# A change to a kernel

A Trainium2 kernel in raw Bass. Each change is traced through the code before it is run; then its result is given, and at the end why.

## The inputs

From the reference program:

~~~python
D_MODEL = 1024
BATCH = 1
SEQ = 2048
DEPTH = 1
DEC_BATCH = 8
DEC_SEQ = 4
PAST_LEN = 4096
PAGE_SIZE = 128
HEAD_DIM = 64
W_ATTN = D_MODEL // 2
N_HEADS_A = W_ATTN // HEAD_DIM
W_RG = D_MODEL - W_ATTN
N_RG_BLOCKS = 8
RG_BLOCK = W_RG // N_RG_BLOCKS
CONV_WIDTH = 4
RG_C = 8.0
Q_BLOCK = 128
N_GROUPS = 4
EXPERTS_PER_GROUP = 8
N_EXPERTS = N_GROUPS * EXPERTS_PER_GROUP
TOP_K = 2
D_EXPERT = D_MODEL // 2
EXPERT_BLOCK = 128
RMS_EPS = 1e-6
D_IN = 3 * W_ATTN + 2 * W_RG
SB_BIAS_NEAR = -2.0
SB_BIAS_FAR = -9.0
kernel_name = 'hymba_stickbreak_rglru_hmoe_step'
~~~

The reference program's inputs, by name, type and shape:

~~~text
x_prompt: float32 [1, 2048, 1024]
x_sample: float32 [8, 4, 1024]
cache_k: float32 [1, 320, 128, 8, 64]
cache_v: float32 [1, 320, 128, 8, 64]
state_conv: float32 [1, 8, 3, 512]
state_h: float32 [1, 8, 512]
page_table: int32 [8, 32]
c_prompt: float32 [1, 1024]
c_sample: float32 [8, 1024]
w_ada: float32 [1, 1024, 6144]
b_ada: float32 [1, 6144]
norm_mix: float32 [1, 1024]
norm_ffn: float32 [1, 1024]
w_in: float32 [1, 1024, 2560]
sb_bias: float32 [1, 8]
norm_attn: float32 [1, 8, 64]
conv_w: float32 [1, 4, 512]
conv_b: float32 [1, 512]
rg_wa: float32 [1, 8, 64, 64]
rg_ba: float32 [1, 512]
rg_wx: float32 [1, 8, 64, 64]
rg_bx: float32 [1, 512]
rg_lambda: float32 [1, 512]
norm_rg: float32 [1, 512]
w_out: float32 [1, 1024, 1024]
w_group: float32 [1, 1024, 4]
b_group: float32 [1, 4]
w_router: float32 [1, 1024, 32]
b_router: float32 [1, 32]
w1: float32 [1, 32, 1024, 512]
w3: float32 [1, 32, 1024, 512]
w2: float32 [1, 32, 512, 1024]
final_norm: float32 [1024]
~~~

## The kernel

This version passes the check below. Parts that the changes do not touch are left out, as marked.

~~~python
import math
from contextlib import ExitStack
import numpy as np
import concourse.bass as bass
from concourse import mybir
F32 = mybir.dt.float32
BF16 = mybir.dt.bfloat16
I32 = mybir.dt.int32
U32 = mybir.dt.uint32
ALU = mybir.AluOpType
ACT = mybir.ActivationFunctionType
AX_X = mybir.AxisListType.X
P = 128
# ... lines 14 to 16 left out
BS, TS = 8, 4
NS = BS * TS
NTOK = SEQ + NS
PAST, PAGE = 4096, 128
NPAGES = PAST // PAGE
NPHYS = 320
H, DH = 8, 64
WA = H * DH
WR = D - WA
FC = WR // P
CONV = 4
RGC = 8.0
NG, EPG = 4, 8
NE = NG * EPG
# ... lines 31 to 33 left out
STRIPS = 4
Q = P // STRIPS
UNITS = G // Q
# ... lines 37 to 43 left out
GRP = 512
NGRP = SEQ // GRP
TPG = GRP // P
NT = SEQ // P
# ... lines 48 to 52 left out
for _name, _rows in (("b_ada", 16), ("norm_mix", KC), ("conv_w", CONV * FC), ("conv_b", FC), ("rg_ba", FC),
                     ("rg_bx", FC), ("rg_lambda", FC), ("norm_rg", FC), ("norm_attn", FC)):
    VEC_ROWS[_name] = (_n, _rows)
# ... lines 56 to 61 stand in the diff
class Kit:
    def __init__(self, nc, stack, clears=True):
        self.nc, self.stack, self.sems = nc, stack, []
        if clears:
            stack.callback(self.clear)
    def sb(self, name, shape, dt=F32):
        return self.stack.enter_context(self.nc.sbuf_tensor(name, shape, dt))
    def ps(self, name, shape, dt=F32):
        return self.stack.enter_context(self.nc.psum_tensor(name, shape, dt))
    def sem(self, name):
        self.sems.append(self.nc.alloc_semaphore(name=name))
        return self.sems[-1]
# ... lines 74 to 82 left out
def modulation_phase(nc, io, keep, sems):
    with ExitStack() as stack:
# ... lines 85 to 106 left out
        ident, ones, cT = keep["ident"], keep["ones"], keep["cT"]
# ... lines 108 to 111 left out
        with nc.Block() as block:
            @block.sync
            def _(sp):
# ... lines 115 to 124 left out
            def _(pool):
# ... lines 126 to 141 left out
            def _(act):
                for name, (row, rows) in VEC_ROWS.items():
                    src = io[name][0]
                    if name in ("conv_w", "norm_attn"):
                        src = src.rearrange("j n -> (j n)")
# ... lines 147 to 173 left out
            def _(pe):
# ... lines 175 to 202 left out
            def _(dve):
# ... lines 204 to 269 left out
NJ = len(JOBS)
def emptied(n, engine):
    return sum(e == engine for _, e in JOBS[:n + 1])
def projection_phase(nc, io, keep, sems):
    with ExitStack() as stack:
        k = Kit(nc, stack)
        x_t, ssq, rstd = keep["x_t"], keep["ssq"], keep["rstd"]
        xnT, xr, xc, ra, ig, yb = (keep[n] for n in ("xnT", "xr", "xc", "ra", "ig", "yb"))
# ... lines 278 to 286 left out
        bank = [k.ps(f"bank{i}", [P, 512]) for i in range(8)]
# ... lines 288 to 290 left out
            k.sem(f"p2_{n}") for n in ("xc", "ga", "th", "m2", "m", "sig", "gp", "gy", "rg", "rq", "rt", "sum", "rgn"))
        st_q, st_v, st_k, st_kT, st_rg, s_stored = (
            k.sem(f"p2_st_{n}") for n in ("q", "v", "k", "kT", "rg", "all"))
        ident, ones, vecT, modT, w_in = (keep[n] for n in ("ident", "ones", "vecT", "modT", "w_in"))
# ... lines 295 to 309 left out
        rows = lambda name: io[name][0, 0].rearrange("(g j p) h d -> g p j (h d)", j=TPG, p=P)
        cols = lambda ap: ap.rearrange("(f p) (g t) -> g p f t", p=P, t=GRP)
        qT_d, kT_d, rgT_d = cols(io["qT_d"]), cols(io["kT_d"]), cols(io["rgT_d"])
        v_d, k_d = rows("v_prompt"), rows("k_prompt")
        with nc.Block() as block:
            @block.sync
            def _(sp):
# ... lines 317 to 354 left out
            def _(pe):
                for g in range(NGRP):
                    def free_bank(name):
                        n = g * NJ + JOB[name]
                        if n >= 8:
                            of, m = divmod(n - 8, NJ)
# ... lines 361 to 364 left out
                    for c in range(KC):
                        ps = free_bank(f"xT{c}")
# ... lines 367 to 369 left out
                    def product(name, parts):
                        ps = free_bank(name)
# ... lines 372 to 376 left out
                    for part in ("xr", "yb", "q"):
                        pe.wait_ge(sems[f"w_{part}"], 16)
                        for f in range(FC):
                            of = wcol[part] + f * P
# ... lines 381 to 385 left out
                    for part in ("v", "k"):
                        pe.wait_ge(sems[f"w_{part}"], 16)
                        of = wcol[part]
# ... lines 389 to 400 left out
            def _(act):
# ... lines 402 to 454 left out
            def _(dve):
# ... lines 456 to 525 left out
            def _(pool):
# ... lines 527 to 535 left out
def sample_projection_phase(nc, io, keep, sems):
    with ExitStack() as stack:
        k = Kit(nc, stack)
        xnT = keep["xnT_s"]
        proj = k.sb("proj_s", [P, 512])
        ext = k.sb("ext_s", [P, FC, BS, CONV - 1 + TS])
        xc, ra, ig, yb, gt, th, hs = (k.sb(f"{n}_s", [P, FC, NS]) for n in ("xc", "ra", "ig", "yb", "gt", "th", "hs"))
# ... lines 543 to 548 left out
        rrow = k.sb("rrow_s", [P, NS])
        EARLY, LOCAL = len(keep["slabs"]), 2
        slab = keep["slabs"] + [k.sb(f"slab3_{i}", [P, 4 * 512])[:, :] for i in range(LOCAL)]
# ... lines 552 to 559 stand in the diff
        ident, ones, vecT, modT, w_in, cT = (keep[n] for n in ("ident", "ones", "vecT", "modT", "w_in", "cT"))
# ... lines 561 to 568 stand in the diff
        with nc.Block() as block:
            @block.sync
            def _(sp):
                for i in range(EARLY, 2 * KC):
                    if i >= EARLY + LOCAL:
                        sp.wait_ge(s["free"], i - EARLY - LOCAL + 1)
# ... lines 575 to 588 left out
            def _(pool):
# ... lines 590 to 594 left out
                pool.wait_ge(s["row"], 2)
                pool.dma_start(io["k_sample"][0].rearrange("b t h d -> (b t) (h d)"), proj[96:96 + NS, :]).then_inc(s["ri"], 16)
                pool.dma_start(io["v_sample"][0].rearrange("b t h d -> (b t) (h d)"), v_row[:, :]).then_inc(s["ri"], 16)
# ... lines 598 to 603 stand in the diff
                for f in range(FC):
                    act.activation(ra[:, f, :], ps["g"][:, f * NS:f * NS + NS], ACT.Sigmoid, bias=vcol("rg_ba", f))
                    at = (FC + f) * NS
                    act.activation(ig[:, f, :], ps["g"][:, at:at + NS], ACT.Sigmoid, bias=vcol("rg_bx", f))
# ... lines 608 to 616 left out
                act.wait_ge(s["pv"], 1)
                act.activation(v_row[:, :], ps["pv"][0:NS, :], ACT.Copy).then_inc(s["row"], 1)
# ... lines 619 to 623 left out
            def _(pe):
# ... lines 625 to 628 left out
                mm.then_inc(s["pj"], 1)
                def modulation(group, first, last):
                    for c in range(first, last):
                        i = KC * group + c
                        pe.wait_ge(s_slab[i], 16)
                        for b in range(4):
                            mm = pe.matmul(ps[f"mod{group}"][32 * b:32 * b + 32, :], cT[:, c, :], slab[i][:, 512 * b:512 * b + 512],
                                           start=(c == 0), stop=(c == KC - 1), skip_group_check=True)
                        mm.then_inc(s["free"], 1)
                modulation(0, 0, 2)
                pe.wait_ge(s["pje"], 1)
# ... lines 640 to 645 stand in the diff
                    for f in range(FC):
                        at = (n * FC + f) * NS
                        mm = pe.matmul(ps["g"][:, at:at + NS], keep["w_gate"][:, n, f, :], xc[:, f, :], start=True, stop=True)
# ... lines 649 to 651 left out
                mm.then_inc(s["pv"], 1)
                modulation(1, 0, KC)
                pe.wait_ge(s["last"], 1)
                pe.wait_ge(s["row"], 2)
# ... lines 656 to 664 left out
            def _(dve):
# ... lines 666 to 668 left out
                dve.tensor_copy(proj[:, :], ps["pj"][:, :]).then_inc(s["pje"], 1)
                dve.wait_ge(s["pje"], 1)
                dve.nop().then_inc(s["row"], 1)
                part4 = lambda name: part(name).rearrange("p f (b t) -> p f b t", b=BS)
                dve.wait_ge(s["pT"], 1)
                dve.tensor_copy(ext[:, :, :, CONV - 1:], part4("xr"))
                dve.tensor_copy(yb[:, :, :], part("yb"))
                for tap in range(CONV):
                    dve.drain()
                    for f in range(FC):
# ... lines 679 to 682 left out
                        else:
                            dve.scalar_tensor_tensor(out=out, in0=ext[:, f, :, tap:tap + TS], scalar=w, in1=out,
                                                     op0=ALU.mult, op1=ALU.add)
                dve.drain().then_inc(s["xc"], 1)
                dve.tensor_tensor(gt[:, :, :], yb[:, :, :], yb[:, :, :], ALU.mult)
                dve.drain()
# ... lines 689 to 701 stand in the diff
                    if group == 0:
                        dve.wait_ge(s["bias"], 128)
                    dve.wait_ge(s["free"], KC * (group + 1))
                    dve.tensor_tensor(mod_rows[:, group, :], ps[f"mod{group}"][:, :], b_rows[:, group, :], ALU.add).then_inc(s["mrow"], 1)
# ... lines 706 to 731 left out
                dve.tensor_copy(conv_row[:, :], ps["pj"][0:NCONV, :]).then_inc(s["lrow"], 1)
                dve.tensor_copy(h_row[:, :], ps["pv"][0:BS + 1, :]).then_inc(s["lrow"], 1)
# ... lines 734 to 740 left out
def attention_phase(nc, io, keep, sems):
    PAIRS, TPAIRS, PPI = H // 2, NT // 2, 20
    ITEMS = [(pair, tp, c) for pair in range(PAIRS) for tp in range(TPAIRS) for c in range(tp // 2, -1, -1)]
    M = len(ITEMS)
    N = 4 * M
    PPC = 4
    CH = PPC * PAGE
# ... lines 748 to 768 stand in the diff
            EVENTS.append((("scores", unit), "act"))
    EVENT = {name: e for e, (name, _) in enumerate(EVENTS)}
    with ExitStack() as stack:
# ... lines 772 to 774 left out
        qT = [shared[:, SEQ * (2 + i):SEQ * (2 + i) + SEQ] for i in range(2)]
        vv = [k.sb(f"vv{i}", [P, NT, P]) for i in range(2)]
# ... lines 777 to 787 stand in the diff
        take_n, leave_n, left_n = k.sb("n_take", [P, TS]), k.sb("n_leave", [P, TS]), k.sb("n_left", [P, TS + 1])
        s_wT, wT_n = k.sb("s_wT", [P, PPC, P]), k.sb("n_wT", [4 * TS, P])
        wide_n, strip = k.sb("n_wide", [P, 4, TS]), k.sb("strip", [P, 4])
        v_new = k.sb("v_new", [4 * TS, WA])
# ... lines 792 to 800 left out
        ob = k.ps("ob", [P, 2, 2 * P])
        sob = k.ps("s_ob", [P, WA])
        s_set, s_z, s_lv, s_tk, s_in, s_sc, s_w, s_t, s_cd, s_ca, s_pv, s_o, s_fill = (
            k.sem(f"p4_{n}") for n in ("set", "z", "lv", "tk", "in", "sc", "w", "t", "cd", "ca", "pv", "o", "fill"))
        s_kq0, s_kq = k.sem("p4_kq_first"), [k.sem(f"p4_kq{i}") for i in range(2)]
# ... lines 806 to 812 stand in the diff
        def item(n):
            pair, tp, c = ITEMS[n // 4]
            tile, par = n % 4 // 2, n % 2
            t = 2 * tp + tile
            return pair, t, c, par, (P * (t % TPG + 1) if c == t // TPG else GRP)
        def turned(eng, *name):
            eng.wait_ge(s_t, EVENT[name] + 1)
        def copied(eng, *name):
            e = EVENT[name]
            engine = EVENTS[e][1]
# ... lines 823 to 833 stand in the diff
                def load(pair, start=0):
                    i, rows = pair % 2, slice(P * pair, P * pair + P)
                    if pair >= 2:
                        sp.wait_ge(s_z, 4 * PPI * (pair - 1))
                    sp.dma_start(qT[i][:, start:], io["qT_d"][rows, start:]).then_inc(s_kq[i], 16)
                    sp.dma_start(kT[i][:, start:], io["kT_d"][rows, start:]).then_inc(s_kq[i], 16)
                    if pair >= 2:
                        sp.wait_ge(s_pv, PPI * (pair - 1))
                    sp.dma_start(vv[i][:, :, :], io["v_prompt"][0, 0].rearrange("(t p) h d -> p t (h d)", p=P)[:, :, rows]).then_inc(s_v[i], 16)
                def zero_rows(piece):
                    for half in range(2):
# ... lines 845 to 850 stand in the diff
                    sp.dma_start(v_new[:, :], io["v_sample"][0, 4 * hb:4 * hb + 4].rearrange("b t h d -> (b t) (h d)")).then_inc(s_vn, 16)
                sp.dma_start(qT[0][:, 0:GRP], io["qT_d"][0:P, 0:GRP]).then_inc(s_kq0, 16)
                sp.dma_start(kT[0][:, 0:GRP], io["kT_d"][0:P, 0:GRP]).then_inc(s_kq0, 16)
                sp.dma_start(pages[:, :], io["page_table"].rearrange("(a b) n -> a (b n)", a=1)).then_inc(s_pg, 16)
                load(0, GRP)
                for j in range(4):
                    at = slice(32 * j, 32 * j + 32)
                    sp.dma_start(gain[at, :], io["norm_attn"][0].unsqueeze(1).to_broadcast([H, TS, DH])).then_inc(s_small, 16)
# ... lines 859 to 875 stand in the diff
                            if u == 2:
                                new_rows(1)
                            if u in (4, 8):
# ... lines 879 to 885 stand in the diff
                sp.dma_start(keep["rowsP"][:, :, :], io["mod_d"][0:1, :].to_broadcast([P, 4 * D])).then_inc(sems["rows"], 16)
                sp.wait_ge(s_spv, PPC * NU)
                sp.dma_start(keep["w_out"][:, 1, :, :], w_out_d[:, :, 512:1024]).then_inc(sems["w_out1"], 16)
                sp.wait_ge(s_fill, 48 * NE)
            @block.gpsimd
            def _(pool):
# ... lines 892 to 905 left out
                pool.affine_select(out=low[:, :], in_=low[:, :], compare_op=ALU.is_gt, fill=-1.0e30, base=0,
                                   pattern=[[-1, TS]], channel_multiplier=1)
                pool.affine_select(out=band[:, :, :], in_=band[:, :, :], compare_op=ALU.is_ge, fill=0.0, base=0,
                                   pattern=[[-32, 4], [-TS, H]], channel_multiplier=1)
                pool.drain()
# ... lines 911 to 925 stand in the diff
                    _, t, c, par, cols = item(n)
                    m = n // 4
                    turned(act, "turn", n)
                    if m >= 2:
# ... lines 930 to 940 stand in the diff
                        act.wait_ge(s_spv, PPC * u)
                    act.activation(s_wT[:, :, :], bank("w_turn", u)[:, :].rearrange("p (i q) -> p i q", i=PPC), ACT.Copy).then_inc(s_ca, 1)
                def scores(u):
                    turned(act, "scores", u)
# ... lines 945 to 948 left out
                    act.activation(s_take[:, :], z[:, :], ACT.Sigmoid, scale=SCALE, bias=bias[:, 0:1]).then_inc(s_ca, 1)
                def new_scores(hb):
# ... lines 951 to 957 left out
                    act.activation(take_n[:, :], z[:, 0:TS], ACT.Sigmoid, scale=SCALE, bias=bias[:, 0:1]).then_inc(s_ca, 1)
# ... lines 959 to 963 left out
                def outputs(m):
                    pair, tp, c = ITEMS[m]
                    if c == 0:
                        act.wait_ge(s_pv, m + 1)
                        act.activation(oT[:, pair, 2 * P * tp:2 * P * tp + 2 * P], ob[:, (pair * TPAIRS + tp) % 2, :], ACT.Copy).then_inc(s_o, 1)
# ... lines 969 to 981 stand in the diff
                        scores(u)
                    if p == 15 and u in (NY, NU):
                        normalise(u // NY - 1)
                    if n < N:
                        pair, _, _, par, cols = item(n)
                        head = 2 * pair + par
                        act.wait_ge(s_z, n + 1)
                        if n >= 4:
                            act.wait_ge(s_sc, n - 3)
                            turned(act, "turn", n - 4)
                        act.activation(leave[n % 4][:, 0:cols], zb[n % 3][:, 0:cols], ACT.Sigmoid, scale=-SCALE,
                                       bias=keep["nbiasP"][:, head:head + 1]).then_inc(s_lv, 1)
                        act.activation(take[n % 4][:, 0:cols], zb[n % 3][:, 0:cols], ACT.Sigmoid, scale=SCALE,
                                       bias=keep["biasP"][:, head:head + 1]).then_inc(s_tk, 1)
                for m in (M - 2, M - 1):
# ... lines 997 to 1028 stand in the diff
                        dve.wait_ge(s_nv, hb)
                    dve.tensor_copy(wT_n[:, :], bank("new_turn", hb)[0:4 * TS, 0:P]).then_inc(s_cd, 1)
                def new_scan(hb):
                    copied(dve, "new_scores", hb)
# ... lines 1033 to 1038 left out
                    dve.tensor_tensor(wide_n[:, :, :], strip[:, :].unsqueeze(2).to_broadcast([P, 4, TS]),
                                      take_n[:, :].unsqueeze(1).to_broadcast([P, 4, TS]), ALU.mult).then_inc(s_nw, 1)
# ... lines 1041 to 1050 left out
                def gather(hb):
                    dve.wait_ge(s_spv, PPC * NY * (hb + 1))
                    dve.tensor_tensor(o_all[:, :, :], sob[:, :].rearrange("p (h d) -> p h d", h=H),
                                      own[:, :].unsqueeze(2).to_broadcast([P, H, DH]), ALU.mult).then_inc(s_so, 1)
# ... lines 1055 to 1062 left out
                def out(hb):
                    turned(dve, "out", hb)
                    src = bank("out", hb)[0:DH, 0:P].rearrange("d (j f two q) -> d two f j q", j=4, f=FC, two=2)
                    for par in range(2):
                        dst = keep["oT_new"][64 * par:64 * par + 64, :, :].rearrange("d f (b t) -> d f b t", b=BS)
# ... lines 1068 to 1085 stand in the diff
                    if p == 18 and 0 <= u < NU:
                        scan(u)
                    if p == 14 and u in (NY, NU):
                        gather(u // NY - 1)
# ... lines 1090 to 1100 stand in the diff
                        dve.tensor_scalar(nbias[:, :], bias[:, :], -1.0, None, ALU.mult).then_inc(s_nb, 1)
                        dve.tensor_reduce(own[:, :], band[:, :, :].rearrange("p j h -> p h j"), AX_X, ALU.add)
                        dve.tensor_reduce(strip[:, :], band[:, :, :], AX_X, ALU.add)
# ... lines 1104 to 1108 left out
            def _(pe):
                pe.wait_ge(s_set, 1)
                def free(*name):
                    e = EVENT[name]
                    if e >= 3:
                        copied(pe, *EVENTS[e - 3][0])
                    return bank(*name)
                def scores(m, tile):
                    pair, tp, c = ITEMS[m]
                    t = 2 * tp + tile
                    diagonal = c == tp // 2
                    cols = item(4 * m + 2 * tile)[4]
                    if m == 0 and tile == 0:
                        pe.wait_ge(s_kq0, 32)
                    elif (m == 2 if pair == 0 else m % PPI == 0) and tile == 0:
                        pe.wait_ge(s_kq[pair % 2], 32 * (pair // 2) + 32)
                    n = 4 * m + 2 * tile
                    if n:
                        pe.wait_ge(s_tk, n - 1)
                    for par in range(2):
                        half = slice(64 * par, 64 * par + 64)
# ... lines 1130 to 1132 left out
                            mm.then_inc(s_z, 1)
                    if diagonal:
                        for par in range(2):
# ... lines 1136 to 1142 stand in the diff
                    mm.then_inc(s_t, 1)
                def values(m, half):
                    pair, tp, c = ITEMS[m]
# ... lines 1146 to 1151 left out
                    if half == 0:
                        if firsts:
                            if m:
                                pe.wait_ge(s_o, pair * TPAIRS + tp)
                            if tp == 0:
                                pe.wait_ge(s_v[pair % 2], 16 * (pair // 2) + 16)
                        copied(pe, "turn", 4 * m)
                        copied(pe, "turn", 4 * m + 3)
                    for j in chunks:
                        q0 = 0 if j * P < cols0 else P
                        for par in range(2):
                            mm = pe.matmul(o[64 * par:64 * par + 64, q0:2 * P], vv[pair % 2][:, c * TPG + j, 64 * par:64 * par + 64],
                                           wT[m % 2][par][:, j, :, :].rearrange("p i q -> p (i q)")[:, q0:2 * P],
# ... lines 1165 to 1187 stand in the diff
                    pe.wait_ge(s_sw, u + 1)
                    to = free("w_turn", u)
                    for i in range(PPC):
                        mm = pe.transpose(to[:, i * P:i * P + P], s_take[:, i * P:i * P + P], ident[:, :])
                    mm.then_inc(s_t, 1)
                def sample_values(u, i):
                    g = PPC * u + i
                    if i == 0:
                        copied(pe, "w_turn", u)
                    pe.wait_ge(s_vp[g % 2], 64 * (g // 2) + 64)
                    for j in range(4):
                        mm = pe.matmul(sob[32 * j:32 * j + 32, :], s_wT[:, i, 32 * j:32 * j + 32], vp[g % 2][:, j, :],
                                       start=False, stop=False, skip_group_check=True)
                    mm.then_inc(s_spv, 1)
# ... lines 1202 to 1220 left out
                def out(hb):
                    pe.wait_ge(s_on, hb + 1)
                    pe.transpose(free("out", hb)[0:DH, 0:P], o_row[:, :], ident[:, :]).then_inc(s_t, 1)
                scores(0, 0)
                for n in range(TICKS):
# ... lines 1226 to 1229 left out
                    u, p = place(n)
                    if p == 0 and u in (1, NY + 1):
                        new_turn(u // NY)
                    if p == 0 and u in (NY + 1, NU + 1):
# ... lines 1234 to 1241 stand in the diff
                        sample_scores(u)
                    if 6 <= n < N + 6 and n % 2 == 0:
# ... lines 1244 to 1251 stand in the diff
    b_r = k.sb("b_r", [P, RW])
    o_sq, o_rs = k.sb("o_sq6", [P, FC, P]), k.sb("o_rs6", [P, FC, P])
    heads = k.sb("heads", [P, P])
# ... lines 1255 to 1272 left out
    both = k.sb("both", [P, NE], BF16)
    cnt, place, pick = k.sb("cnt", [P, NE]), k.sb("place", [P, NE]), k.sb("pick", [P, NE])
# ... lines 1275 to 1290 left out
    s_sc = [k.sem(f"p6_sc_{i}") for i in range(3)]
    ident, oT = keep["ident"], keep["oT"]
    gates = keep["gates"]
    rows = {P: keep["rowsP"], NS: keep["rowsS"]}
# ... lines 1295 to 1297 left out
    size = [NS] + [P] * NT
# ... lines 1299 to 1316 left out
        for at, name in enumerate(("w1", "w3")):
# ... lines 1318 to 1341 left out
        for half in range(2):
# ... lines 1343 to 1462 left out
    def vector(dve):
# ... lines 1464 to 1475 left out
        def residual(i, half):
            n = size[i]
            cols = slice(half * 512, half * 512 + 512)
# ... lines 1479 to 1532 left out
            dve.tensor_tensor(both[p, :], h[p, 0, :], h[p, 1, :], ALU.add).then_inc(s["both"], 1)
# ... lines 1534 to 1553 left out
        dve.wait_ge(sems["rows"], 32)
# ... lines 1555 to 1619 left out
    def emptied(sp, which):
        if which == "oT":
            sp.wait_ge(s["fe"], NT)
        elif which == "w_out":
            sp.wait_ge(s["mm1"], NTL)
        elif which == "low":
            sp.wait_ge(s["mm1"], NTL)
            sp.wait_ge(s["x1"], NTL)
        elif which == "mid":
            sp.wait_ge(s["xn"], NTL)
            sp.wait_ge(s["lg"], NTL)
        else:
            for b in range(3):
                sp.wait_ge(s_sc[b], 64 * len(range(b, NTL, 3)))
    return sync, gpsimd, scalar, tensor, vector, emptied, gates_scalar, gates_vector
def experts_of(nc, io, keep, sems, k, emptied, gates_scalar, gates_vector):
    SLOTS = 3
# ... lines 1637 to 1646 left out
    PARTS = [(u, half) for u in range(UNITS) for half in range(2)]
    s_in = [k.sem(f"p7_in_u{u}_h{half}") for u, half in PARTS]
    s_w13 = [k.sem(f"p7_w13{i}") for i in range(SLOTS)]
    s_w2 = [k.sem(f"p7_w2{i}") for i in range(SLOTS)]
    src = {n: io[n][0] for n in ("w1", "w3", "w2")}
    def blocks_of(eng, e):
        return eng.value_load(keep["n_blocks"][0:1, e:e + 1], min_val=1, max_val=CAP // G - 1)
    def experts(eng, body, before=None):
        count = eng.alloc_register(f"blocks_{eng.engine.name}")
# ... lines 1656 to 1662 left out
        return eng.snap(count, min_val=NE, max_val=MAX_BLOCKS)
# ... lines 1664 to 1670 left out
        for landed in s_in:
# ... lines 1672 to 1704 left out
        def part(buffer, row, u, half):
            return pool.dma_start(x_in[64 * half:64 * half + 64, buffer, u * (XW // 2):(u + 1) * (XW // 2)].rearrange("p a n -> p (a n)"),
                                  in_strips(io[f"xs_d{half}"], row, u))
# ... lines 1708 to 1722 left out
        for at, (u, half) in enumerate(PARTS):
            part(slice(0, 1), 0, u, half).then_inc(s_in[at], 16)
        pool.wait_ge(sems["placed"], 1)
        count = pool.alloc_register("blocks_loaded")
# ... lines 1727 to 1742 left out
        for landed in s_in:
# ... lines 1744 to 1857 left out
        both = [k.ps(f"both8{i}", [P, D]) for i in range(SETS)]
# ... lines 1859 to 1862 left out
        rows = {P: keep["rowsP"], NS: keep["rowsS"]}
        dest_u, gates = keep["ydest_u"], keep["gates"]
        y_out = io["y_prompt"][0]
        size = [NS] + [P] * NT
# ... lines 1867 to 1949 left out
        keep = {
            "ident": k.sb("ident", [P, P]), "ones": k.sb("ones", [P, P]), "eps": k.sb("eps", [P, 1]),
            "vecT": k.sb("vecT", [P, NVEC]), "biasP": k.sb("biasP", [P, H]), "nbiasP": k.sb("nbiasP", [P, H]),
        }
        keep["q_blk"] = k.sb("q_blk", [P, BS, H // 2, H * TS])
        keep["kT_new"] = k.sb("kT_new", [P, FC, NS])
# ... lines 1956 to 2029 left out
~~~

## The check

Each version is built for the chip and then run in the instruction-level simulator with its race detector on. The run must end, and the outputs must be finite and agree with the reference within bounds. A version can fail by a data race, a semaphore race, a deadlock, NaN or inf, wrong values, a read of memory that it has not written, or a refusal by the build. The simulator fills memory that was never written with NaN and refuses most reads of bytes that still belong to an earlier tile.

## Change 1, to the kernel above

~~~diff
--- before.py
+++ after.py
@@ -56,6 +56,7 @@
     _n += _rows
 NVEC = _n
 SHIFT1, SCALE1 = 0, KC
+TURNED = 4
 WCOL = {"q": 0, "k": WA, "v": 2 * WA, "xr": 3 * WA, "yb": 3 * WA + WR}
 def ds(start, size):
     return bass.ds(start, size)
@@ -552,8 +553,9 @@
         slab += slab[0:2 * KC - EARLY - LOCAL]
         b_rows = k.sb("b_rows", [P, 2, 512])
         mod_rows = k.sb("mod_rows3", [P, 2, 512])
-        ps = {n: k.ps(f"ps3_{n}", [P, 512]) for n in ("pj", "pv", "pT", "g", "rms", "mod0", "mod1")}
-        s = {n: k.sem(f"p3_{n}") for n in ("pj", "pv", "pje", "pT", "ext", "row", "xc",
+        proj_c = k.sb("proj_c", [P, 512])
+        ps = {n: k.ps(f"ps3_{n}", [P, 512]) for n in ("pj", "pv", "pT", "pC", "g", "rms", "mod0", "mod1")}
+        s = {n: k.sem(f"p3_{n}") for n in ("pj", "pv", "pje", "pce", "pT", "pC", "ext", "row", "xc",
                                             "gate", "ri", "th", "m2", "m", "gp", "sig", "h", "last", "lastT", "rg", "rq", "rms",
                                             "rt", "lrow", "st", "bias", "mrow", "free")}
         s_slab = [sems[f"slab{i}"] for i in range(EARLY)] + [k.sem(f"p3_slab{i}") for i in range(EARLY, 2 * KC)]
@@ -561,8 +563,8 @@
         PARTS = ("xr", "yb", "q", "k")
         w_ada = io["w_ada"][0].rearrange("(c p) n -> c p n", p=P)
         seqs = lambda t: t[:, :, :].rearrange("p f (b t) -> p f b t", b=BS)
-        def part(name):
-            return ps["pT"][:, :].rearrange("p (f j t) -> p f j t", f=FC, j=4)[:, :, PARTS.index(name), :]
+        def part(name, of="pT"):
+            return ps[of][:, :].rearrange("p (f j t) -> p f j t", f=FC, j=4)[:, :, PARTS.index(name), :]
         def vcol(name, n):
             r = VEC_ROWS[name][0] + n
             return vecT[:, r:r + 1]
@@ -598,6 +600,9 @@
                 pool.wait_ge(s["ri"], 32)
             @block.scalar
             def _(act):
+                act.wait_ge(s["pj"], 1)
+                act.activation(proj_c[:, :].rearrange("p (c s n) -> p c s n", c=FC, s=STRIPS),
+                               ps["pj"][:, :].rearrange("p (s c n) -> p c s n", c=FC, s=STRIPS), ACT.Copy).then_inc(s["pce"], 1)
                 act.wait_ge(s["gp"], 1)
                 act.activation(gt[:, :, :], gt[:, :, :], ACT.Sigmoid, scale=GELU_OUT).then_inc(s["sig"], 1)
                 act.wait_ge(s["gate"], 1)
@@ -640,6 +645,10 @@
                 for f in range(FC):
                     mm = pe.transpose(ps["pT"][:, f * P:f * P + P], proj[:, f * P:f * P + P], ident[:, :])
                 mm.then_inc(s["pT"], 1)
+                pe.wait_ge(s["pce"], 1)
+                for f in range(FC):
+                    mm = pe.transpose(ps["pC"][:, f * P:f * P + P], proj_c[:, f * P:f * P + P], ident[:, :])
+                mm.then_inc(s["pC"], 1)
                 modulation(0, 2, KC)
                 pe.wait_ge(s["xc"], 1)
                 for n in range(2):
@@ -689,13 +698,14 @@
                 dve.tensor_scalar(gt[:, :, :], gt[:, :, :], GELU_IN, 1.0, ALU.mult, ALU.add)
                 dve.drain()
                 dve.tensor_tensor(gt[:, :, :], gt[:, :, :], yb[:, :, :], ALU.mult).then_inc(s["gp"], 1)
-                dve.tensor_copy(seqs(keep["kT_new"]), part4("k"))
-                for pair in range(H // 2):
-                    for half in range(2):
-                        rows = slice(64 * half, 64 * half + 64)
-                        c0 = (2 * pair + half) * TS
-                        dve.tensor_copy(keep["q_blk"][rows, :, pair, c0:c0 + TS],
-                                        part("q")[rows, pair, :].rearrange("p (b t) -> p b t", b=BS))
+                dve.wait_ge(s["pC"], 1)
+                dve.tensor_copy(keep["kT_new"][:, :, :], part("k", "pC"))
+                for f in range(FC):
+                    for strip in range(STRIPS):
+                        rows = slice(Q * strip, Q * strip + Q)
+                        c0 = (2 * strip + f // 2) * TS
+                        dve.tensor_copy(keep["q_blk"][rows, :, f, c0:c0 + TS],
+                                        part("q", "pC")[rows, f, :].rearrange("p (b t) -> p b t", b=BS))
                 dve.wait_ge(s["sig"], 1)
                 dve.tensor_tensor(yb[:, :, :], yb[:, :, :], gt[:, :, :], ALU.mult)
                 def modulation(group):
@@ -748,21 +758,21 @@
     NY = PAST // CH
     NU = 2 * NY
     FIRST, WINDOW, TICKS = 3, 19, N + 8
+    PAGES = [(j, i) for j in range(4) for i in range(PPC)]
+    SLOTS, VALUES = 8, (4, 7, 10, 13)
     def place(n):
         return divmod(n - FIRST, WINDOW) if n >= FIRST else (-1, 0)
     EVENTS = []
     for n in range(TICKS):
         unit, p = place(n)
         if 2 <= n < N + 2:
-            EVENTS.append((("turn", n - 2), "dve" if (n - 2) % 4 == 0 else "act"))
+            EVENTS.append((("turn", n - 2), "act"))
         if p == 0 and unit in (1, NY + 1):
             EVENTS.append((("new_turn", unit // NY), "dve"))
         if p == 0 and unit in (NY + 1, NU + 1):
             EVENTS.append((("out", unit // NY - 1), "dve"))
         if p == 2 and 1 <= unit <= NU:
             EVENTS.append((("w_turn", unit - 1), "act"))
-        if p < 4 * FC and 0 <= unit < NU:
-            EVENTS.append((("k_turn", unit, p), "dve" if p in (3, 7, 11) else "act"))
         if p == 16 and unit in (0, NY):
             EVENTS.append((("new_scores", unit // NY), "act"))
         if p == 17 and 0 <= unit < NU:
@@ -777,11 +787,11 @@
         mask, identb = k.sb("mask", [P, P], BF16), k.sb("identb", [P, P], BF16)
         zeros = k.sb("zeros", [P, D // 2])
         take = [k.sb(f"take{i}", [P, GRP]) for i in range(4)]
-        leave = [k.sb(f"leave{i}", [P, GRP]) for i in range(4)]
+        leave = [k.sb(f"leave{i}", [P, GRP + 1]) for i in range(4)]
         left = [k.sb(f"left{i}", [P, GRP + 1]) for i in range(4)]
         wT = [[k.sb(f"wT{i}{par}", [P, 4, 2, P]) for par in range(2)] for i in range(2)]
         pages = k.sb("pages", [1, BS * NPAGES], I32)
-        kp = [keep["w_out"][:, 0, PPC * i:PPC * i + PPC, :] for i in range(2)]
+        kp = [keep["w_out"][:, 0, i, :] for i in range(SLOTS)]
         vp = [keep["w_out"][:, 1, PPC * i:PPC * i + PPC, :] for i in range(2)]
         kTs = [keep["rows_mem"][j // 2][:, 2 * (j % 2):2 * (j % 2) + 2, :].rearrange("p a (b n) -> p (a b) n", n=CH) for j in range(4)]
         s_take, s_leave, s_left = k.sb("s_take", [P, CH]), k.sb("s_leave", [P, CH]), k.sb("s_left", [P, CH + 1])
@@ -806,7 +816,8 @@
         s_v = [k.sem(f"p4_v{i}") for i in range(2)]
         s_pg, s_small, s_vn, s_band, s_nb, s_sw, s_nw, s_spv, s_nv, s_so, s_os, s_rs, s_on = (
             k.sem(f"p5_{n}") for n in ("pg", "small", "vn", "band", "nb", "sw", "nw", "spv", "nv", "so", "os", "rs", "on"))
-        s_kp = [k.sem(f"p5_k{i}") for i in range(2)]
+        s_kp = [k.sem(f"p5_k{i}") for i in range(SLOTS)]
+        s_kd, s_wp = k.sem("p5_kd"), k.sem("p5_wp")
         s_vp = [k.sem(f"p5_v{i}") for i in range(2)]
         ident, oT = keep["ident"], keep["oT"]
         cache = {name: io[name][0].rearrange("n p h d -> n p (h d)") for name in ("cache_k", "cache_v")}
@@ -823,11 +834,14 @@
             eng.wait_ge(s_ca if engine == "act" else s_cd, sum(other == engine for _, other in EVENTS[:e + 1]))
         def bank(*name):
             return tb[EVENT[name] % 3]
-        def page(eng, which, dst, sem, u, j):
-            first = (4 * (u // NY) + j) * NPAGES + (NY - 1 - u % NY) * PPC
-            for i in range(PPC):
-                number = eng.value_load(pages[0:1, first + i:first + i + 1], min_val=0, max_val=NPHYS - 1)
-                eng.dma_start(dst[:, i, :], cache[which][ds(number, 1)].rearrange("a p n -> (a p) n")).then_inc(sem, 16)
+        def page(eng, u, j, i):
+            at = (4 * (u // NY) + j) * NPAGES + (NY - 1 - u % NY) * PPC + i
+            return eng.value_load(pages[0:1, at:at + 1], min_val=0, max_val=NPHYS - 1)
+        def k_page(u, p):
+            g = 4 * PPC * u + p
+            return kp[g % SLOTS], s_kp[g % SLOTS], (g // SLOTS + 1) * (16 * STRIPS)
+        def keys(j, f):
+            return kTs[j].rearrange("p f n -> p (f n)").rearrange("p (b f r) -> p f b r", f=FC, r=Q)[:, f]
         with nc.Block() as block:
             @block.sync
             def _(sp):
@@ -845,6 +859,8 @@
                         sp.dma_start(io[f"xs_d{half}"][piece * CAP:piece * CAP + G, :], zeros[0:G, :]).then_inc(s_fill, 16)
                     sp.dma_start(io["ys_d"][piece * Y_PIECE:piece * Y_PIECE + Y_PIECE, :].rearrange("(r t) (h n) -> r (t h) n", t=2, h=2),
                                  zeros[0:Y_PIECE // 2, :].unsqueeze(1).to_broadcast([Y_PIECE // 2, 4, D // 2])).then_inc(s_fill, 16)
+                def emptied(u, p):
+                    sp.wait_ge(s_kd, 4 * PPC * u + p + 1)
                 def new_rows(hb):
                     if hb:
                         sp.wait_ge(s_nv, hb)
@@ -859,17 +875,21 @@
                     sp.dma_start(bias[at, :], io["sb_bias"][0].unsqueeze(1).unsqueeze(2).to_broadcast([H, TS, 1])).then_inc(s_small, 16)
                 sp.wait_ge(s_pg, 16)
                 for u in range(NU):
-                    for j in range(4):
-                        g = 4 * u + j
-                        if g >= 2:
-                            turned(sp, "k_turn", (g - 2) // 4, 4 * ((g - 2) % 4) + FC - 1)
-                        page(sp, "cache_k", kp[g % 2], s_kp[g % 2], u, j)
-                        if g == 1:
+                    for p, (j, i) in enumerate(PAGES):
+                        g = 4 * PPC * u + p
+                        if g >= SLOTS:
+                            emptied(*divmod(g - SLOTS, 4 * PPC))
+                        dst, landed, _ = k_page(u, p)
+                        src = cache["cache_k"][ds(page(sp, u, j, i), 1)]
+                        for strip in range(STRIPS):
+                            sp.dma_start(dst[:, strip * P:strip * P + P],
+                                         src[:, strip * Q:strip * Q + Q, :].rearrange("a t (s n) -> s (a t) n", n=P)).then_inc(landed, 16)
+                        if g == SLOTS - 1:
                             new_rows(0)
                             sp.wait_ge(s_set, 1)
-                        if j == 1 and u:
+                        if p == 2 * PPC - 1 and u:
                             zero_rows(2 * u - 1)
-                        if j == 3:
+                        if p == 4 * PPC - 1:
                             zero_rows(2 * u)
                             if u == 1:
                                 load(1)
@@ -879,7 +899,7 @@
                                 load(u // 4 + 1)
                 zero_rows(2 * NU - 1)
                 w_out_d = io["w_out"][0].rearrange("(c p) n -> p c n", p=P)
-                turned(sp, "k_turn", NU - 1, 4 * FC - 1)
+                sp.wait_ge(s_kd, TURNED * PPC * NU)
                 sp.dma_start(keep["w_out"][:, 0, :, :], w_out_d[:, :, 0:512]).then_inc(sems["w_out0"], 16)
                 turned(sp, "scores", NU - 1)
                 sp.dma_start(keep["rowsS"][:, :, :], io["mod_d"][1:, :].unsqueeze(1).to_broadcast([BS, TS, 4 * D])).then_inc(sems["rows"], 16)
@@ -911,15 +931,29 @@
                 pool.affine_select(out=band[:, :, :], in_=band[:, :, :], compare_op=ALU.is_ge, fill=0.0, base=TS - 1,
                                    pattern=[[32, 4], [TS, H]], channel_multiplier=-1)
                 pool.drain().then_inc(s_band, 1)
-                pool.wait_ge(s_pg, 16)
-                for g in range(PPC * NU):
+                def v_pages(g, samples):
                     u, i = divmod(g, PPC)
                     if g >= 2:
                         pool.wait_ge(s_spv, g - 1)
-                    for j in range(4):
-                        at = (4 * (u // NY) + j) * NPAGES + (NY - 1 - u % NY) * PPC + i
-                        number = pool.value_load(pages[0:1, at:at + 1], min_val=0, max_val=NPHYS - 1)
-                        pool.dma_start(vp[g % 2][:, j, :], cache["cache_v"][ds(number, 1)].rearrange("a p n -> (a p) n")).then_inc(s_vp[g % 2], 16)
+                    for j in samples:
+                        pool.dma_start(vp[g % 2][:, j, :], cache["cache_v"][ds(page(pool, u, j, i), 1)].rearrange("a p n -> (a p) n")).then_inc(s_vp[g % 2], 16)
+                def weights(n):
+                    cols = item(n)[4]
+                    pool.wait_ge(s_tk, n + 1)
+                    pool.wait_ge(s_sc, n + 1)
+                    pool.tensor_tensor(take[n % 4][:, 0:cols], take[n % 4][:, 0:cols], left[n % 4][:, 1:cols + 1], ALU.mult).then_inc(s_wp, 1)
+                pool.wait_ge(s_pg, 16)
+                for g in range(2):
+                    v_pages(g, range(4))
+                for n in range(TICKS):
+                    if n % 2 == 0 and 0 <= n - 1 < N:
+                        weights(n - 1)
+                    for late, samples in ((1, (0, 1)), (2, (2, 3))):
+                        u, p = place(n - late)
+                        if p in VALUES and 1 <= u <= NU:
+                            g = PPC * (u - 1) + VALUES.index(p) + 2
+                            if g < PPC * NU:
+                                v_pages(g, samples)
             @block.scalar
             def _(act):
                 def turn(n):
@@ -930,11 +964,6 @@
                         act.wait_ge(s_pv, m - 1)
                     act.activation(wT[m % 2][par][:, 0:cols // P, t % 2, :], bank("turn", n)[:, 0:cols].rearrange("p (j q) -> p j q", q=P),
                                    ACT.Copy).then_inc(s_ca, 1)
-                def k_turn(u, p):
-                    turned(act, "k_turn", u, p)
-                    if u:
-                        turned(act, "scores", u - 1)
-                    act.activation(kTs[p // FC][:, p % FC, :], bank("k_turn", u, p)[:, :], ACT.Copy).then_inc(s_ca, 1)
                 def w_turn(u):
                     turned(act, "w_turn", u)
                     if u:
@@ -969,13 +998,11 @@
                 for n in range(TICKS + 1):
                     if n % 4 == 2 and 8 <= n < N:
                         outputs(n // 4 - 2)
-                    if 0 <= n - 3 < N and (n - 3) % 4:
+                    if 0 <= n - 3 < N:
                         turn(n - 3)
                     u, p = place(n - 1)
                     if p == 2 and 1 <= u <= NU:
                         w_turn(u - 1)
-                    if p < 4 * FC and p not in (3, 7, 11) and 0 <= u < NU:
-                        k_turn(u, p)
                     if p == 16 and u in (0, NY):
                         new_scores(u // NY)
                     if p == 17 and 0 <= u < NU:
@@ -997,32 +1024,37 @@
                     outputs(m)
             @block.vector
             def _(dve):
+                def multiplied(n):
+                    dve.wait_ge(s_wp if n % 2 else s_w, n // 2 + 1)
                 def first(n):
                     _, t, c, _, cols = item(n)
-                    if n >= 4:
-                        dve.wait_ge(s_w, n - 3)
                     if c == t // TPG:
+                        if n >= 4:
+                            multiplied(n - 4)
                         dve.memset(left[n % 4][:, cols:cols + 1], 1.0).then_inc(s_in, 1)
+                def scanned(n):
+                    _, t, c, _, cols = item(n)
+                    dve.wait_ge(s_lv, n + 1)
+                    if c == t // TPG:
+                        dve.wait_ge(s_in, sum(item(m)[2] == item(m)[1] // TPG for m in range(n + 1)))
+                        size, carry = cols, left[n % 4][:, cols:cols + 1]
                     else:
-                        dve.tensor_copy(left[n % 4][:, GRP:], left[n % 4][:, 0:1]).then_inc(s_in, 1)
+                        multiplied(n - 4)
+                        size, carry = GRP + 1, left[n % 4][:, 0:1]
+                    dve.tensor_tensor_scan(left[n % 4][:, 0:size][:, ::-1], leave[n % 4][:, 0:size][:, ::-1], leave[n % 4][:, 0:size][:, ::-1],
+                                           carry, ALU.mult, ALU.bypass).then_inc(s_sc, 1)
                 def weights(n):
                     cols = item(n)[4]
                     dve.wait_ge(s_tk, n + 1)
                     dve.wait_ge(s_sc, n + 1)
                     dve.tensor_tensor(take[n % 4][:, 0:cols], take[n % 4][:, 0:cols], left[n % 4][:, 1:cols + 1], ALU.mult).then_inc(s_w, 1)
-                def turn(n):
-                    _, t, c, par, cols = item(n)
-                    m = n // 4
-                    turned(dve, "turn", n)
-                    if m >= 2:
-                        dve.wait_ge(s_pv, m - 1)
-                    dve.tensor_copy(wT[m % 2][par][:, 0:cols // P, t % 2, :],
-                                    bank("turn", n)[:, 0:cols].rearrange("p (j q) -> p j q", q=P)).then_inc(s_cd, 1)
                 def k_turn(u, p):
-                    turned(dve, "k_turn", u, p)
+                    rows, landed, count = k_page(u, p)
+                    j, i = PAGES[p]
+                    dve.wait_ge(landed, count)
                     if u:
                         turned(dve, "scores", u - 1)
-                    dve.tensor_copy(kTs[p // FC][:, p % FC, :], bank("k_turn", u, p)[:, :]).then_inc(s_cd, 1)
+                    dve.transpose(kTs[j].rearrange("p f n -> p (f n)")[:, i * GRP:i * GRP + GRP], rows).then_inc(s_kd, 1)
                 def new_turn(hb):
                     turned(dve, "new_turn", hb)
                     if hb:
@@ -1068,18 +1100,19 @@
                         last = dve.tensor_copy(dst[:, :, 4 * hb:4 * hb + 4, :], src[:, par])
                     last.then_inc(s_cd, 1)
                 dve.memset(left_n[:, TS:], 1.0)
+                for i in range(4):
+                    dve.memset(leave[i][:, GRP:], 1.0)
+                dve.drain()
                 first(0)
                 for n in range(TICKS + 1):
-                    if 0 <= n - 3 < N and (n - 3) % 4 == 0:
-                        turn(n - 3)
                     u, p = place(n - 1)
                     if p == 0 and u in (1, NY + 1):
                         new_turn(u // NY)
                     if p == 0 and u in (NY + 1, NU + 1):
                         out(u // NY - 1)
-                    if p in (3, 7, 11) and 0 <= u < NU:
+                    if p < 4 * PPC and 0 <= u < NU:
                         k_turn(u, p)
-                    if 0 <= n - 1 < N:
+                    if 0 <= n - 1 < N and n % 2:
                         weights(n - 1)
                     if p == 17 and u in (0, NY):
                         new_scan(u // NY)
@@ -1090,11 +1123,7 @@
                     if p == 17 and u in (NY, NU):
                         scaled(u // NY - 1)
                     if n < N:
-                        _, t, c, _, cols = item(n)
-                        dve.wait_ge(s_lv, n + 1)
-                        dve.wait_ge(s_in, n + 1)
-                        dve.tensor_tensor_scan(left[n % 4][:, 0:cols][:, ::-1], leave[n % 4][:, 0:cols][:, ::-1], leave[n % 4][:, 0:cols][:, ::-1],
-                                               left[n % 4][:, cols:cols + 1], ALU.mult, ALU.bypass).then_inc(s_sc, 1)
+                        scanned(n)
                     if n == 1:
                         dve.wait_ge(s_small, 16 * 8)
                         dve.wait_ge(s_band, 1)
@@ -1136,7 +1165,7 @@
                             pe.matmul(zb[(n + par) % 3][:, cols - P:cols], identb[:, :], mask[:, :], start=False, stop=True).then_inc(s_z, 1)
                 def turn(n):
                     cols = item(n)[4]
-                    pe.wait_ge(s_w, n + 1)
+                    pe.wait_ge(s_wp if n % 2 else s_w, n // 2 + 1)
                     to = free("turn", n)
                     for j in range(cols // P):
                         mm = pe.transpose(to[:, j * P:j * P + P], take[n % 4][:, j * P:j * P + P], ident[:, :])
@@ -1165,23 +1194,13 @@
                                            start=(firsts and j == 0), stop=(last and j == cols1 // P - 1), skip_group_check=True)
                     if chunks[-1] == cols1 // P - 1:
                         mm.then_inc(s_pv, 1)
-                def k_turn(u, p):
-                    j, f = p // FC, p % FC
-                    g = 4 * u + j
-                    if f == 0:
-                        pe.wait_ge(s_kp[g % 2], 64 * (g // 2) + 64)
-                    to = free("k_turn", u, p)
-                    for i in range(PPC):
-                        mm = pe.transpose(to[:, i * P:i * P + P], kp[g % 2][:, i, f * P:f * P + P], ident[:, :])
-                    mm.then_inc(s_t, 1)
                 def sample_scores(u):
                     hb = u // NY
-                    copied(pe, "k_turn", u, 11)
-                    copied(pe, "k_turn", u, 15)
+                    pe.wait_ge(s_kd, TURNED * PPC * (u + 1))
                     z = free("scores", u)
                     for f in range(FC):
                         for j in range(4):
-                            mm = pe.matmul(z[32 * j:32 * j + 32, :], keep["q_blk"][:, 4 * hb + j, f, :], kTs[j][:, f, :],
+                            mm = pe.matmul(z[32 * j:32 * j + 32, :], keep["q_blk"][:, 4 * hb + j, f, :], keys(j, f),
                                            start=(f == 0), stop=(f == FC - 1), skip_group_check=True)
                     mm.then_inc(s_t, 1)
                 def w_turn(u):
@@ -1234,8 +1253,6 @@
                         out(u // NY - 1)
                     if p == 2 and 1 <= u <= NU:
                         w_turn(u - 1)
-                    if p < 4 * FC and 0 <= u < NU:
-                        k_turn(u, p)
                     if p == 16 and u in (0, NY):
                         new_scores(u // NY)
                     if p == 17 and 0 <= u < NU:
@@ -1244,8 +1261,8 @@
                         values((n - 6) // 4, (n - 6) % 4 // 2)
                     if p == 3 and u in (1, NY + 1):
                         new_values(u // NY)
-                    if p in (4, 7, 10, 13) and 1 <= u <= NU:
-                        sample_values(u - 1, (p - 4) // 3)
+                    if p in VALUES and 1 <= u <= NU:
+                        sample_values(u - 1, VALUES.index(p))
 def router(nc, io, keep, sems, k):
     w_out = keep["w_out"]
     w_r = k.sb("w_r", [P, KC, RW])
~~~

### Trace

1. The diff in order.
 - `TURNED = 4`: a constant.
 - Sample projection: adds `proj_c` [128,512], PSUM `pC`, semaphores `pce` and `pC`. ACT permutes `pj`, PE transposes the result, and DVE fills `kT_new` and `q_blk` from `pC`.
 - Attention set-up: all `turn` events become "act", `k_turn` events go, `leave` gains a column, `kp` becomes 8 slots, `s_kp` becomes 8, `s_kd` and `s_wp` are new.
 - SP: four strip DMAs per key page, gated by `s_kd`.
 - Pool: value pages interleaved with odd `weights`.
 - ACT: all turns, no key copies.
 - DVE: 513-wide scan, even weights, key transposes.
 - PE: key turns removed, `keys(j, f)` as moving operand.

2. PSUM in the sample phase. `ps` now has eight [P,512] fp32 tensors of 2 KiB, eight banks. The projection phase also takes eight `bank{i}`, so no kept PSUM tensor stands in the way. `proj_c` adds 2 KiB per partition of SBUF; the total cannot be formed.

3. Feature order of `proj_c`. The write maps `proj_c[c*128+s*32+n] = pj[s*128+c*32+n]`. After transposing column block f, partition s*32+n of `pC` holds feature s*128+f*32+n. Its head is 2s+f//2, and `c0 = (2 * strip + f // 2) * TS` names the same head on rows 32s..32s+31. `kT_new` takes the same order with tokens in their old order, so new scores contract like features.

4. Does `pC` have complete handshakes? ACT waits `pj`, increments `pce`; PE waits `pce`, then increments `pC`; DVE waits `pC` before reading. ACT's following wait on `gp` comes after its copy, and `gp` does not need `pC`. There is no cycle. Later PE reuse of `pj` follows the `pce` wait on the same queue, so ACT's read has finished.

5. Do ACT and DVE collide on `pj`? DVE runs `dve.tensor_copy(proj[:, :], ps["pj"][:, :])`, and nothing printed orders it against ACT's new read. DVE's preceding wait is left out. Both are reads, so the bytes do not race. The Trainium skill's PSUM page does say that ScalarE and VectorE reading one bank and quadrant together raise a collision on silicon. Whether the simulator's detector counts two reads is not settled by the code. This remains open as a B risk.

6. Key page layout. Strip DMA: source `[4, 32, 128]`, destination [128,128], so `dst[s*32+t, strip*128+n]` is token strip*32+t, feature s*128+n. Element counts match; the differing grouping has precedent in the `bias` DMA, [8,4,1] into 32 rows. The Vector page states that a DVE transpose works on independent 32×32 blocks. Hence output partition s*32+r, column strip*128+b*32+t holds feature s*128+b*32+r. `keys(j, f)` picks columns (i*4+strip)*128+f*32+t: 16 × 32 = 512 tokens in order, feature s*128+f*32+r. That equals the query order of step 3.

7. Key slots. Page g uses slot g%8 and waits `(g // 8 + 1) * 64`; four DMAs give 64. For g=8, SP waits `s_kd >= 1`, the transpose of page 0; for g=255 it waits 248. The next round's increments on one semaphore start only after the earlier page was consumed, so no partial counts mix. `kp[i]` is `w_out[:, 0, i, :]`, eight disjoint [128,512] pieces, while `vp` lies in half 1. The final `w_out` load waits `4*4*16 = 256`, every transpose.

8. `kTs` reuse. DVE waits `turned(dve, "scores", u - 1)` before writing unit u; PE waits `s_kd >= 16*(u+1)` before reading. For u=0, pages 0..15 are transposed at DVE loop indices 4..19, and PE asks at tick 20. Those DVE indices depend only on earlier PE ticks and on pages already requested. SP at u=4, p=15 has passed the wait for page (4,7) before `load(2)` waits `s_z >= 80` and `s_pv >= 20`. Ticks to about 85 can supply those, needing pages already issued. No cycle.

9. Scan. Diagonal items keep size `cols`, with the memset one as carry. Other items run 513 columns reversed: first product is `leave[512]` × carry, and `leave[512]` was set to 1.0 and drained. ACT writes only `0:cols`, at most 512. The carry `left[n%4][:, 0:1]` comes from n-4, the previous chunk of the same tile and head. Could the scalar be stale or overwritten? `multiplied(n - 4)` waits a product that itself waited `s_sc >= n-3`, so both the old scan and its reader are done. The scan emits column 0 last, after the initial carry was used.

10. `s_in` counts. Only diagonals increment. Items 0..7 are diagonal (tp=0 and 1 have one chunk each), so n=7 waits 8; items 8..11 (tp=2, c=1) raise it to 12; item 12 uses the carry path without waiting `s_in`. The `first` call sites are partly left out, but each call adds only on a diagonal, which matches the sum.

11. Split products. DVE runs at odd loop indices, items 0,2,…; Pool at even indices, items 1,3,…,319 with N=320. Waiters use `n // 2 + 1` on the matching semaphore: item 5 needs `s_wp >= 3`, which items 1,3,5 supply; item 319 needs 160. Pool's operands `take` and `left` are SBUF. ACT overwrites `take` only after `turned(act, "turn", n - 4)`, which follows the product. `leave` is guarded by `s_sc >= n-3`.

12. Value pages. Pool preloads g=0,1, then at p=4,7,10,13 plus one and two ticks loads samples (0,1) and (2,3) of g+2. The wait `s_spv >= g-1` means page g-2 consumed. Each page still gives 64. Last g=63 comes from u=16, p=7, tick 314, with issue at 316 below 328. Pool's wait at tick n concerns PE tick n-1 or n-2; PE's turn there needs a product Pool has already issued. No deadlock.

13. Bank ring. Consumers of `turn` are all ACT and `s_ca` counts follow `EVENTS`; DVE events are now only the rarer ones. PE's event order remains turn, new_turn, out, w_turn, new_scores, scores. `free` asks for e-3, whose copier runs on an earlier or the same loop index without needing the blocked event. `copied(pe, "turn", 4 * m + 3)` covers all four ACT copies.

14. Builder questions. The `(a t)` merge has a of size 1, and `keys` is a 16×32 strided moving pattern of 512 columns; neither breaks a printed hardware rule. Semaphore growth is about ten.

15. Weighing. No layout, count or ordering fault is found. The riskiest access is ACT's new read of `pj` beside DVE's, which is read against read; its bytes are protected from overwrite by `pe.wait_ge(s["pce"], 1)`. A collision report is the chief residual risk. The forecast is a pass.

Verdict before the run: it passes the check (chance of passing: 66 in 100).

### Result

The version failed with a data race.

~~~text
PsumBankConflict: PSUM bank conflict (core 0): Activation READ(ps3_pj) and the earlier DVE READ(ps3_pj) both use PSUM bank 0, partitions 0-31, and nothing orders them: the earlier instruction is DVE instruction #264 and engine Activation is only synchronized with DVE instructions through #261.
Prior Instruction I-2498 : DVE TensorCopy wait:S[p3_pj]>=1 out=[dt.float32@proj_s_set:[[512, 128], [1, 512]]] in=[dt.float32@ps3_pj_set:[[512, 128], [1, 512]]]  update:S[p3_pje]++1
Current Instruction I-2306 : ACT Activation wait:S[p3_pj]>=1 out=[dt.float32@proj_c_set:[[512, 128], [1, 512]]] in=[dt.float32@ps3_pj_set:[[512, 128], [32, 4], [128, 4], [1, 32]], 0, 1, 0] func=ActivationFunctionType.Copy  update:S[p3_pce]++1
~~~

## Trying a fix

Step 5 found it: I-2498, DVE's `proj` copy, and I-2306, ACT's `proj_c` copy, both read `ps3_pj` in bank 0 after only `p3_pj >= 1`. ACT, synchronized through DVE #261, must follow #264; that copy's existing `pje` increment supplies the order.

~~~diff
--- before.py
+++ after.py
@@ -601,5 +601,5 @@
             @block.scalar
             def _(act):
-                act.wait_ge(s["pj"], 1)
+                act.wait_ge(s["pje"], 1)
                 act.activation(proj_c[:, :].rearrange("p (c s n) -> p c s n", c=FC, s=STRIPS),
                                ps["pj"][:, :].rearrange("p (s c n) -> p c s n", c=FC, s=STRIPS), ACT.Copy).then_inc(s["pce"], 1)
~~~

`pje` rises when DVE's read of `pj` completes, and that read itself follows the projection, so ACT is ordered behind both. DVE needs nothing from ACT before that copy, so no cycle arises; PE still waits for `pce` before reusing the bank. No count or space changes. The remaining risk is a second fault in the attention phase, such as the 513-column scan, the strip DMAs or the Pool products, which this early report may have hidden. Chance of passing: 77 in 100.

The patched version passed the check.

The pass confirms the missing order: ACT's copy now waits for the DVE copy's `pje`. The patch cures the fault; the run was not on a chip. It gives up the overlap of the two reads. "Must follow #264" is too strong: either order would do, and DVE could wait for `pce` instead. "DVE needs nothing from ACT" leans on left-out lines 666 to 668; the run showed no deadlock.

## Why change 1 failed

The deciding rule is on the Trainium skill's PSUM page and in the message: two engines on one bank and quadrant need an order, reads against reads included. Before the change, the printed lines have only DVE copying `pj` at this point.

A chip would be exposed to harm: the page reports, on trn2, an error status and mostly wrong data for ScalarE and VectorE reads that overlap.

The trace in hindsight. Step 5 found the right pair and then let it go: "Whether the simulator's detector counts two reads is not settled by the code." It leaned on "Both are reads, so the bytes do not race", although a bank conflict does not concern bytes. The step itself cited the page's rule that such reads collide, and the check runs with the race detector on, so an unordered pair should have decided the case. The check's wording does not name a PSUM bank conflict; the result shows that one counts as a data race.

PE's later `pce` wait orders PE after ACT, not ACT against DVE. Step 15 repeated the slip: it found no ordering fault and pointed to protection "from overwrite", which is true but does not answer a bank conflict.

Step 12 names only the last tick for page 63: the page is issued at ticks 315 and 316, two samples each, and both lie below 328.

To carry over. When a change adds a second engine's access to a PSUM bank, look for semaphore waits that order it, directly or through another engine, against every other engine's access to that bank and quadrant, reads included; a shared wait on the producer gives no such order.
